# A change to a kernel

A Trainium2 kernel in raw Bass. Each change is traced through the code before it is run; then its result is given, and at the end why.

## The inputs

From the reference program:

~~~python
D_MODEL = 1024
BATCH = 1
SEQ = 512
DEPTH = 2
DEC_BATCH = 1
DEC_SEQ = 32
PAST_LEN = 512
CHUNK = 64
N_RET_HEADS = 4
RET_DK = 128
RET_DV = 256
RET_ROPE_THETA = 10000.0
N_DIFF_HEADS = 8
DIFF_HD = 64
DIFF_ROT = DIFF_HD // 4
ROPE_THETA = 500000.0
Q_BLOCK = 128
D_FF = 2816
CONV_W = 3
EPS = 1e-6
RET_QK = N_RET_HEADS * RET_DK
RET_V = N_RET_HEADS * RET_DV
DIFF_W = N_DIFF_HEADS * 2 * DIFF_HD
SPLITS = (RET_QK, RET_QK, RET_V, RET_V, DIFF_W, DIFF_W, DIFF_W, D_MODEL, D_MODEL)
IN_W = sum(SPLITS)
kernel_name = 'hybrid_retention_diffattn_streaming_step'
_drawn_inputs = setup_inputs
def setup_inputs(seed: int = 0) -> dict:
    key = jax.random.key(seed)
    ks = jax.random.split(key, 24)
    def nrm(k, shape, scale):
        return jax.random.normal(k, shape, jnp.float32) * scale
    return {
        'x_prompt': nrm(ks[0], (BATCH, SEQ, D_MODEL), 1.0),
        'x_sample': nrm(ks[1], (DEC_BATCH, DEC_SEQ, D_MODEL), 1.0),
        'cache_k': nrm(ks[2], (DEPTH, DEC_BATCH, PAST_LEN, N_DIFF_HEADS, 2 * DIFF_HD), 1.0),
        'cache_v': nrm(ks[3], (DEPTH, DEC_BATCH, PAST_LEN, N_DIFF_HEADS, 2 * DIFF_HD), 1.0),
        'state_ret': nrm(ks[4], (DEPTH, DEC_BATCH, N_RET_HEADS, RET_DK, RET_DV), 0.5),
        'state_conv': nrm(ks[5], (DEPTH, DEC_BATCH, CONV_W - 1, 2 * D_FF), 1.0),
        'norm1_g': 1.0 + nrm(ks[6], (DEPTH, D_MODEL), 0.05),
        'w_in': nrm(ks[7], (DEPTH, D_MODEL, IN_W), D_MODEL ** -0.5),
        'ret_norm_g': 1.0 + nrm(ks[8], (DEPTH, RET_DV), 0.05),
        'q_norm_g': 1.0 + nrm(ks[9], (DEPTH, DIFF_HD), 0.05),
        'k_norm_g': 1.0 + nrm(ks[10], (DEPTH, DIFF_HD), 0.05),
        'lambda_q1': nrm(ks[11], (DEPTH, DIFF_HD), 0.1),
        'lambda_k1': nrm(ks[12], (DEPTH, DIFF_HD), 0.1),
        'lambda_q2': nrm(ks[13], (DEPTH, DIFF_HD), 0.1),
        'lambda_k2': nrm(ks[14], (DEPTH, DIFF_HD), 0.1),
        'diff_norm_g': 1.0 + nrm(ks[15], (DEPTH, 2 * DIFF_HD), 0.05),
        'w_branch_a': nrm(ks[16], (DEPTH, RET_V, D_MODEL), RET_V ** -0.5),
        'w_branch_b': nrm(ks[17], (DEPTH, DIFF_W, D_MODEL), DIFF_W ** -0.5),
        'w_out': nrm(ks[18], (DEPTH, D_MODEL, D_MODEL), D_MODEL ** -0.5),
        'norm2_g': 1.0 + nrm(ks[19], (DEPTH, D_MODEL), 0.05),
        'w_up': nrm(ks[20], (DEPTH, D_MODEL, 2 * D_FF), D_MODEL ** -0.5),
        'conv_w': nrm(ks[21], (DEPTH, CONV_W, 2 * D_FF), CONV_W ** -0.5),
        'conv_b': nrm(ks[22], (DEPTH, 2 * D_FF), 0.02),
        'w_down': nrm(ks[23], (DEPTH, D_FF, D_MODEL), D_FF ** -0.5),
    }
def setup_inputs(seed=0):
    import zlib
    import numpy as np
    out = dict(_drawn_inputs(seed))
    spreads = {}
    factors = {'conv_b': 2.787}
    for name, (base, spread) in spreads.items():
        noise = np.random.default_rng([zlib.crc32(name.encode()), seed]).standard_normal(out[name].shape)
        drawn = base * np.exp(spread * noise) if base else spread * noise
        out[name] = __import__('jax').numpy.asarray(drawn.astype(out[name].dtype))
    for name, factor in factors.items():
        out[name] = (out[name] * factor).astype(out[name].dtype)
    return out
~~~

## The kernel

This version passes the check below. Parts that the changes do not touch are left out, as marked.

~~~python
from contextlib import ExitStack, contextmanager
import numpy as np
import concourse.bass as bass
from concourse import mybir
F32 = mybir.dt.float32
F32R = mybir.dt.float32r
ALU = mybir.AluOpType
ACT = mybir.ActivationFunctionType
AX = mybir.AxisListType.X
ds = bass.ds
P = 128
DEPTH = 2
D_MODEL = 1024
SEQ = 512
DEC = 32
PAST = 512
TOK = SEQ + DEC
HALF = TOK // 2
NT = SEQ // P
TILES = NT + 1
ROWS = [P] * NT + [DEC]
RET_HEADS, RET_DK, RET_DV = 4, 128, 256
DIFF_HEADS, DIFF_HD, DIFF_ROT = 8, 64, 16
HW = 2 * DIFF_HD
CHUNK = 64
D_FF = 2816
EPS = 1e-6
KC = D_MODEL // P
UC = 256
# ... lines 30 to 32 left out
FT = D_FF // P
FB = FT // 2
DOWN = [[4, 4, 3], [3, 3, 3, 2]]
GP = TOK + 2
NEG = -1.0e30
NVEC = 19
ORDER = [("N", 1), ("D", 4), ("R", 2), ("M", 1), ("F", 2)]
def shape_tables():
    f = np.float32
    pos = np.zeros((P, TILES), f)
    for m in range(NT):
        pos[:, m] = m * P + np.arange(P)
    pos[:DEC, NT] = PAST + np.arange(DEC)
    def rope(half, theta):
        inv = (f(theta) ** (-np.arange(half, dtype=f) / f(half))).astype(f)
        ang = (pos[:, :, None] * inv).astype(f)
        return np.cos(ang).astype(f), np.sin(ang).astype(f)
    rc, rs = rope(RET_DK // 2, 10000.0)
    dc, dsn = rope(DIFF_ROT // 2, 500000.0)
    log_g = np.log1p(-np.exp2(-5.0 - np.arange(RET_HEADS, dtype=f))).astype(f)
    ks = f(RET_DK ** -0.5)
    rel = np.arange(SEQ, dtype=f)[None, :] - np.arange(P, dtype=f)[:, None]
    decay = np.where(rel[:, None, :] >= 0, np.exp(log_g[None, :, None] * np.maximum(rel, 0)[:, None, :]), 0) * ks
    zeta = np.zeros((P, TILES, RET_HEADS), f)
    for m in range(NT):
        zeta[:, m] = np.exp(log_g * (SEQ - 1.0 - pos[:, m:m + 1])) * ks
    zeta[:DEC, NT] = np.exp(log_g * (DEC - 1.0 - np.arange(DEC, dtype=f)[:, None])) * ks
    xi = np.exp(log_g[:, None] * (np.arange(DEC, dtype=f) + 1.0))
    lam = [0.8 - 0.6 * np.exp(-0.3 * l) for l in range(DEPTH)]
    small = np.concatenate([
        np.eye(P, dtype=f), rc.reshape(P, -1), rs.reshape(P, -1), dc.reshape(P, -1), dsn.reshape(P, -1),
        zeta.reshape(P, -1), np.broadcast_to(xi.reshape(1, -1), (P, RET_HEADS * DEC)),
        np.broadcast_to(np.exp(log_g * f(DEC))[None], (P, RET_HEADS)),
        np.broadcast_to(np.array([[lam[0], lam[1], 1 - lam[0], 1 - lam[1]]]), (P, 4))], axis=1)
    return small.astype(f), np.ascontiguousarray(decay.astype(f).reshape(P, RET_HEADS * SEQ))
# ... lines 68 to 81 left out
class Stream:
    def __init__(self, eng, name, known, seen, handles):
        self.e, self.known, self.seen, self.handles = eng, known, seen, handles
# ... lines 85 to 88 left out
        self.last = None
# ... lines 90 to 99 left out
        self.phase, self.here, self.last, self.waited = phase, {}, None, {}
# ... lines 101 to 113 left out
        self.last = None
# ... lines 115 to 117 left out
    def at(self, sem, key=None, k=None):
        if k is None:
            k = self.known.keys[(self.phase, sem, key)] if self.known else 1
        k = max(k, self.waited.get(sem, k))
        if sem in self.pending and k > self.waited[sem]:
            self.settle()
        self.waited[sem] = k
        self.pending.add(sem)
        if self.known is None:
            return self.handles(sem), 1
        c = self.known
        if self.phase == "P":
            return self.handles(sem), k
        value = c.per.get("P", {}).get(sem, 0) + k
        if self.phase == "end":
            return self.handles(sem), value + DEPTH * c.layer(sem)
        value += c.start(self.phase).get(sem, 0)
        if c.layer(sem):
            value = self.layer * c.layer(sem) + value
        each = c.per.get(self.phase, {}).get(sem, 0)
        if self.index is not None and each:
            value = self.index * each + value
        return self.handles(sem), value
    def own(self):
        sem, k = self.last or (self.step, self.here.get(self.step, 0))
        return self.at(sem, k=k)
    def up(self, sem, key=None, n=1):
        self.pending.clear()
        self.here[sem] = self.here.get(sem, 0) + n
        if key is not None:
            assert (self.phase, sem, key) not in self.seen.keys, (self.phase, sem, key)
            self.seen.keys[(self.phase, sem, key)] = self.here[sem]
        if n == 1:
            self.last = (sem, self.here[sem])
        return self.handles(sem), n
    def note(self, sem, key):
        self.seen.keys[(self.phase, sem, key)] = self.here[sem]
    def settle(self):
        self.e.sem_inc(self.handles("settled"), 1)
        self.pending.clear()
# ... lines 158 to 160 left out
def program(nc, A, known):
    seen = Counts()
    handles = {}
    ctx = ExitStack()
    with ctx:
# ... lines 166 to 169 left out
        def sb(name, shape, dt=F32, stack=ctx):
            return stack.enter_context(nc.sbuf_tensor(name, shape, dt))
        x = sb("x", [P, TILES, D_MODEL])
        hl1 = sb("hl1", [P, KC, 2, TOK], F32R)
        xs = sb("xs", [P, KC, 2, DEC], F32R)
# ... lines 175 to 178 left out
        small = sb("small", [P, nsmall])
        at = 0
        def take(n):
            nonlocal at
            at += n
            return small[:, at - n:at]
        ident = take(P)
# ... lines 186 to 188 left out
        dsin = take(TILES * 8).rearrange("p (m d) -> p m d", m=TILES)
        zeta = take(TILES * 4).rearrange("p (m h) -> p m h", m=TILES)
# ... lines 191 to 199 stand in the diff
        mhalf = sb("mhalf", [P, 60])
        ss = sb("ss", [P, 60])
# ... lines 202 to 205 left out
        odif = sb("odif", [P, TILES, D_MODEL])
# ... lines 207 to 209 left out
        mer = sb("mer", [P, KC, TOK], F32, mix)
        with ExitStack() as s:
            qz = sb("qz", [P, 2, 2 * TOK], F32, s)
            kdT = sb("kdT", [P, 2, TOK], F32, s)
            vd = sb("vd", [P, TILES, UC], F32, s)
            rawq = sb("rawq", [P, TILES, UC], F32, s)
            rawk = sb("rawk", [P, TILES, UC], F32, s)
            prob = sb("prob", [P, 2, 1024], F32, s)
            aT = sb("aT", [P, 2, SEQ], F32, s)
# ... lines 219 to 224 left out
            nmax = sb("nmax", [P, 2, 2], F32, s)
# ... lines 226 to 247 left out
        with ExitStack() as s:
            xn = sb("xn", [P, TILES, D_MODEL], F32, s)
        with ExitStack() as s:
            act = sb("act", [P, FB, 2, GP], F32R, s)
            acts = sb("acts", [P, FB, 2, DEC], F32R, s)
            up = sb("up", [P, 2, 2, GP + 2], F32, s)
            ca = sb("ca", [P, 2, GP], F32, s)
            th = sb("th", [P, GP], F32, s)
# ... lines 256 to 258 left out
        ps = ctx.enter_context(nc.psum_tensor("ps", [P, 4096], F32))
        BANK = dict(mm0=0, mm1=512, s0=1024, s0b=1536, s1=2048, s1b=2560, t=3072, o=3584)
        UP_BANKS = (("mm0", "mm1", "t", "o"), ("s0", "s1", "s0b", "s1b"))
        NORM_BANKS = ("mm0", "t", "s0", "s1")
        DOWN_BANKS = ("mm0", "mm1", "s0", "s0b", "s1")
        def pv(bank, rows, n, off=0):
            return ps[0:rows, BANK[bank] + off:BANK[bank] + off + n]
# ... lines 266 to 299 left out
        def cache_load(S, e, l, i, hh, name):
            src = A[f"cache_{name}"][ds(l, 1), 0, :, ds(i * 2 + hh, 1), :].rearrange("a (c p) h d -> p (a c h) d", p=P)
# ... lines 302 to 307 left out
        def sync_program(S):
            e = S.e
            def load_unit(j, what):
                e.wait_ge(*S.at("w_ready", k=j - 2))
                slot = f"raw{j % 2}"
                if isinstance(what, tuple):
                    nk, src = what
                    v = src.rearrange("a (c p) n -> p (a c) n", p=P)
                    r = raw[:, j % 2, 0:nk * 512].rearrange("p (c n) -> p c n", c=nk)
                    cut = [(0, nk - 1), (nk - 1, nk)]
# ... lines 318 to 320 left out
                r = raw[:, j % 2, :].rearrange("p (c n) -> p c n", c=KC)
                if len(what) == 2:
                    for c0, n, src in what:
                        e.dma_start(r[:, :, c0:c0 + n], src.rearrange("a (c p) n -> p (a c) n", p=P)).then_inc(*S.up(slot, n=16))
                else:
# ... lines 326 to 348 stand in the diff
                        us = units(phase, l, i)
                        assert len(us) == UNITS[phase]
                        if phase == "D":
                            for j, what in enumerate(us):
                                load_unit(j, what)
                                if j == 1:
                                    e.wait_ge(*S.at("o_ready", k=0))
                                    e.wait_ge(*S.at("t_ready", k=0))
                                    e.wait_ge(*S.at("pool_step", k=0))
# ... lines 358 to 395 left out
        def pool_program(S):
            e = S.e
            def lo(phase, j):
                n = prep_len(phase, j)
                s = j % 2
                e.wait_ge(*S.at("hi_ready", k=j)) if phase != "P" else e.wait_ge(*S.at("hi_ready", ("hi", 0)))
                e.tensor_tensor(wlo[:, s, 0:n], raw[:, s, 0:n], whi[:, s, 0:n].bitcast(F32), ALU.subtract).then_inc(*S.up("w_ready", ("lo", j)))
            def power(n, key, at=0):
                e.wait_ge(*S.at("dve_step", ("ms", key)))
                e.tensor_tensor(rstd[:, at:at + n], ms[:, at:at + n], mhalf[:, at:at + n], ALU.pow).then_inc(
                    *S.up("pool_step", ("rstd", key)))
            S.prime("w_ready", 2)
            S.prime("pool_step", 1)
            e.memset(mhalf[:, :], -0.5).then_inc(*S.up("pool_step"))
            lo("P", 0)
# ... lines 411 to 416 stand in the diff
                    power(20, "q")
# ... lines 418 to 439 left out
        def pe_program(S):
            e = S.e
            free = {}
            def acquire(bank, act=0, dve=0):
                if bank not in free:
                    free[bank] = {"act": 0, "dve": 0, "last": ("act", "dve")}
                b = free[bank]
                for who in b["last"]:
                    e.wait_ge(*S.at(f"{who}_free_{bank}", k=b[who]))
                b["last"] = tuple(w for w, n in (("act", act), ("dve", dve)) if n)
                b["act"] += act
                b["dve"] += dve
# ... lines 452 to 457 left out
            def ready(ins, *keys):
                ins.then_inc(*S.up("mm_ready", keys[0]))
                for k in keys[1:]:
                    S.note("mm_ready", k)
            def chunk_ready(c):
                e.wait_ge(*S.at(f"dve_free_{NORM_BANKS[c % 4]}", k=0 if c >= 4 else -1))
            def t_tile(j, col, half, X, act=0, dve=0, bank=None, chunk=None):
# ... lines 465 to 467 left out
                for c in range(KC):
                    w0 = c * UC + col * P
                    hi, lo = (X[:, c, v, half * HALF:(half + 1) * HALF] for v in (0, 1))
# ... lines 471 to 475 left out
                    ins = e.matmul(out, wl, hi, start=False, stop=(c == KC - 1))
                keys = [("T", j, col, half)] + ([("end", j)] if col and half else [])
                ready(ins, *keys)
            def n_tile(j, m, X, XS, act=0, dve=0, chunk=None):
                bank = mm_bank()
                acquire(bank, act, dve)
                if m < NT:
                    out = pv(bank, P, UC)
                    for c in range(KC):
                        hi, lo = (X[:, c, v, m * P:(m + 1) * P] for v in (0, 1))
                        wh, wl = (w[:, j % 2, c * UC:(c + 1) * UC] for w in (whi, wlo))
# ... lines 487 to 490 left out
                        ins = e.matmul(out, lo, wh, start=False, stop=(c == KC - 1))
                    ready(ins, ("N", j, m))
                else:
                    out = pv(bank, 2 * DEC, UC)
                    for c in range(KC):
                        st = XS[:, c, :, :].rearrange("p v s -> p (v s)")
                        e.matmul(out, st, whi[:, j % 2, c * UC:(c + 1) * UC], start=(c == 0), stop=False)
                        ins = e.matmul(out, st, wlo[:, j % 2, c * UC:(c + 1) * UC], start=False, stop=(c == KC - 1))
# ... lines 499 to 510 left out
            def feature_transposes(src, bank, key, act, dve):
                acquire(bank, act, dve)
                for m in range(TILES):
                    ins = e.transpose(pv(bank, P, ROWS[m], m * P), src(m), ident[0:ROWS[m], 0:ROWS[m]])
                ins.then_inc(*S.up("s_ready", key))
            def norm(key):
                acquire("mm1")
                acquire("o")
                acquire("s0b")
                acquire("s1b")
                for c in range(KC):
                    if c == 0:
                        e.wait_ge(*S.at("act_step", ("xn", key)))
                        e.wait_ge(*S.at("dve_step", ("xn", key)))
                    feature_transposes(lambda m: xn[0:ROWS[m], m, c * P:(c + 1) * P], NORM_BANKS[c % 4], ("norm", c), 1, 1)
            S.prime("mm_ready", 1)
            S.prime("pe_step", 1)
# ... lines 528 to 543 stand in the diff
                    norm("n")
                with S.body("D"):
                    start()
                    tile[0] = 0
                    n_unit(0, hl1, xs, before=lambda m: e.wait_ge(*S.at("act_step", k=0)) if m == NT else None, chunk=chunk_ready)
                    def cached_keys(hh):
                        e.wait_ge(*S.at(f"cache_k{hh}", "in"))
                        acquire("t", act=1)
                        for c in range(NT):
                            ins = e.transpose(pv("t", P, P, c * P), kc_n[:, c, :], ident)
                        ins.then_inc(*S.up("t_ready", ("kc", hh)))
# ... lines 555 to 569 left out
                    def scores(n):
                        hh, ib = steps[n]
                        bank = f"s{n % 2}"
                        if ib < NT:
# ... lines 574 to 582 left out
                            for c in range(2):
                                o = c * (TOK + DEC) + ib * P
                                ins = e.matmul(pv(bank, P, keys, c * 512), qz[:, hh, o:o + P], kdT[:, hh, 0:keys],
                                               start=True, stop=True)
                        else:
                            acquire(bank, act=1)
                            e.wait_ge(*S.at("act_free_t", ("kc", hh)))
                            st = qz[:, hh, SEQ:SEQ + 2 * DEC]
                            e.matmul(pv(bank, 2 * DEC, PAST), st, kcT[:, :], start=True, stop=True)
                            ins = e.matmul(pv(bank, 2 * DEC, DEC, PAST), st, kdT[:, hh, SEQ:TOK], start=True, stop=True)
# ... lines 593 to 742 left out
                with S.body("F"):
# ... lines 744 to 751 left out
                    def conv_rows():
                        acquire("t", dve=1)
                        e.wait_ge(*S.at("dve_step", ("cs", FB - 1)))
                        for q in range(4):
                            ins = e.transpose(pv("t", 2 * FB, P, q * P), cs[:, q, :], ident)
                        ins.then_inc(*S.up("t_ready", "cs"))
                    j = FB
                    for hf in range(2):
                        kc = 0
                        for n, nk in enumerate(DOWN[hf]):
                            e.wait_ge(*S.at("w_ready", k=j))
                            if hf == 0:
                                e.wait_ge(*S.at("act_step", ("acts", n)))
                                e.wait_ge(*S.at("dve_step", ("alo", kc + nk - 1)))
# ... lines 766 to 771 stand in the diff
                                    out = ps[:, m * 512:(m + 1) * 512]
                                    hi, lo = (act[:, kc, v, m * P:(m + 1) * P] for v in (0, 1))
# ... lines 774 to 791 stand in the diff
                            conv_rows()
        SOFF = [0, 512, 896, 1152]
        GATE_AT = (0, 7, 9)
        def act_program(S):
            e = S.e
            def hi(phase, j, part):
                n = prep_len(phase, j)
                s = j % 2
                if part == 0:
                    if phase != "P":
                        if j >= 2:
                            e.wait_ge(*S.at("mm_ready", ("end", j - 2)))
                        else:
                            e.wait_ge(*S.at("mm_ready", k=0))
                    e.wait_ge(*S.at(f"raw{s}", k=32 * (j // 2 + 1) if phase != "P" else 32))
                a, b = (0, n // 2) if part == 0 else (n // 2, n)
                if part == 0:
                    e.activation(whi[:, s, a:b], raw[:, s, a:b], ACT.Copy)
                else:
                    e.activation(whi[:, s, a:b], raw[:, s, a:b], ACT.Copy).then_inc(*S.up("hi_ready", ("hi", j)))
# ... lines 812 to 829 left out
            def norm(key):
# ... lines 831 to 834 left out
                for c in range(KC):
# ... lines 836 to 842 left out
                    S.settle()
                    e.activation(hl1[:, c, 0, :], pv(bank, P, TOK), ACT.Copy, scale=g).then_inc(*S.up(f"act_free_{bank}", ("norm", c)))
                for c in range(4, KC):
                    e.wait_ge(*S.at(f"dve_free_{NORM_BANKS[c % 4]}", ("norm", c)))
                e.wait_ge(*S.own())
                e.activation(xs[:, :, :, :].rearrange("p c v s -> p (c v) s"),
                             hl1[:, :, :, SEQ:TOK].rearrange("p c v s -> p (c v) s"), ACT.Copy).then_inc(*S.up("act_step", key=("xs", key)))
            for b in BANK:
                S.prime(f"act_free_{b}", 1)
            S.prime("act_step", 1)
# ... lines 853 to 869 stand in the diff
                with S.body("D") as p:
                    prev = None
                    t = 0
                    for u, (name, buf) in enumerate((("q", rawq), ("k", rawk), ("v", vd))):
                        for m in range(TILES):
# ... lines 875 to 889 left out
                            if u == 1 and m == 0:
                                e.wait_ge(*S.at("dve_step", ("rest", "q")))
                                e.wait_ge(*S.own())
                                e.activation(prob[:, :, :].rearrange("p a b -> p (a b)")[:, 0:TILES * UC],
                                                rawq[:, :, :].rearrange("p a b -> p (a b)"), ACT.Square).then_inc(*S.up("act_step", key=("sq", "q")))
                            if u == 2 and m == 0:
                                e.wait_ge(*S.at("dve_step", ("rest", "k")))
                                e.wait_ge(*S.at("dve_step", ("ss", "q")))
                                e.wait_ge(*S.own())
# ... lines 899 to 904 stand in the diff
                                                 scale=DIFF_HD ** -0.5).then_inc(*S.up(f"act_free_s{hh}", ("q", hh)))
                    e.wait_ge(*S.at("t_ready", ("kc", 0)))
                    e.activation(kcT[:, :], pv("t", P, PAST), ACT.Copy).then_inc(*S.up("act_free_t", ("kc", 0)))
                    cache_load(S, e, l, p, 1, "k")
                    def gate(tt):
                        bank = f"mm{(15 + tt) % 2}"
                        e.wait_ge(*S.at("mm_ready", ("T", 3, tt // 2, tt % 2)))
                        e.wait_ge(*S.own())
                        S.settle()
# ... lines 914 to 916 left out
                    def exps(n):
# ... lines 918 to 923 left out
                        if ib < NT:
                            k = (ib + 1) * P
                            for c in range(2):
                                src = pv(f"s{b}", P, k, c * 512)
# ... lines 928 to 1119 left out
                with S.body("F") as f:
# ... lines 1121 to 1174 left out
                    hi("F", FB + 1, 0)
                    half_tanh(FB - 1)
                    hi("F", FB + 1, 1)
# ... lines 1178 to 1180 left out
                    for hf in range(2):
                        for n, nk in enumerate(DOWN[hf]):
                            if j > FB:
# ... lines 1184 to 1190 stand in the diff
                    for q in range(2):
                        name = ("state_conv_prompt", "state_conv_sample")[q]
                        for s in range(2):
                            dst = A[name][ds(l, 1), 0, :, ds(f * FB * P + s * D_FF, FB * P)].rearrange(
                                "a t (c p) -> c (a t) p", p=P)
                            e.dma_start(dst, csT[s * FB:(s + 1) * FB, 2 * q:2 * q + 2, :]).then_inc(*S.up("cs_out", ("cs", q, s), n=16))
        def squares(S, e, hh, ib, i):
            r = ROWS[ib]
# ... lines 1199 to 1206 left out
        def dve_program(S):
# ... lines 1208 to 1212 left out
            def norm(key, parts):
# ... lines 1214 to 1218 left out
                for m in (0, 2, 4):
                    r = ROWS[m]
                    e.wait_ge(*S.own())
                    e.tensor_scalar(xn[0:r, m, :], x[0:r, m, :], rstd[0:r, m:m + 1], None, ALU.mult).then_inc(
                        *S.up("dve_step", key=("xn", key) if m == NT else None))
                for c in range(KC):
                    o = c if S.phase == "N" else KC + c
                    bank = NORM_BANKS[c % 4]
                    g = vecs[:, ds(S.layer, 1), o:o + 1].rearrange("p a b -> p (a b)")
                    e.wait_ge(*S.at(f"act_free_{bank}", ("norm", c)))
                    e.wait_ge(*S.own())
                    e.scalar_tensor_tensor(out=hl1[:, c, 1, :], in0=pv(bank, P, TOK), scalar=g, in1=hl1[:, c, 0, :].bitcast(F32),
                                           op0=ALU.mult, op1=ALU.subtract).then_inc(*S.up(f"dve_free_{bank}", ("norm", c)))
            for b in BANK:
                S.prime(f"dve_free_{b}", 1)
# ... lines 1234 to 1242 stand in the diff
                e.tensor_tensor(v[:, 0:2, :], v[:, 0:2, :], v[:, 2:4, :], ALU.mult).then_inc(*S.up("dve_step"))
# ... lines 1244 to 1249 stand in the diff
                e.wait_ge(*S.own())
                e.tensor_tensor(lam[:, l:l + 1], lam[:, l:l + 1], lamc[:, l:l + 1], ALU.subtract).then_inc(*S.up("dve_step"))
                e.wait_ge(*S.own())
# ... lines 1253 to 1264 stand in the diff
                with S.body("N"):
# ... lines 1266 to 1284 stand in the diff
                        e.tensor_tensor(buf, pv(bank, DEC, UC), rest[:, 0:UC], ALU.add).then_inc(*S.up(f"dve_free_{bank}"))
                        e.wait_ge(*S.own())
                        e.memset(rinv[:, 0, 2:3], 0.0).then_inc(*S.up("dve_step", key=("rest", name)))
                    def qk_sums(name):
                        e.wait_ge(*S.at("act_step", ("sq", name)))
                        e.wait_ge(*S.own())
                        e.tensor_reduce(ss[:, 0:20], prob[:, :, :].rearrange("p a b -> p (a b)")[:, 0:TILES * UC].rearrange(
                            "p (g d) -> p g d", d=DIFF_HD), AX, ALU.add).then_inc(*S.up("dve_step", key=("ss", name)))
                        mean(20, DIFF_HD, name)
# ... lines 1294 to 1297 left out
                        e.tensor_tensor(b3, b3, rstd[:, 0:20].unsqueeze(2).broadcast_to([P, 20, DIFF_HD]), ALU.mult).then_inc(*S.up("dve_step"))
                        e.wait_ge(*S.own())
                        e.tensor_tensor(b3, b3, qkg[:, ds(lreg, 1), v, :].broadcast_to([P, 20, DIFF_HD]), ALU.mult).then_inc(*S.up("dve_step"))
# ... lines 1301 to 1307 left out
                        e.tensor_tensor(t1, x2, s, ALU.mult).then_inc(*S.up("dve_step"))
                        e.wait_ge(*S.own())
                        e.tensor_tensor(t2, x1, s, ALU.mult).then_inc(*S.up("dve_step"))
                        e.wait_ge(*S.own())
                        e.tensor_tensor(x1, x1, c, ALU.mult).then_inc(*S.up("dve_step"))
                        e.wait_ge(*S.own())
                        e.tensor_tensor(x2, x2, c, ALU.mult).then_inc(*S.up("dve_step"))
                        e.wait_ge(*S.own())
                        e.tensor_tensor(x1, x1, t1, ALU.subtract).then_inc(*S.up("dve_step"))
                        e.wait_ge(*S.own())
                        e.tensor_tensor(x2, x2, t2, ALU.add).then_inc(*S.up("dve_step", key=("rope", name)))
# ... lines 1319 to 1343 left out
                            e.tensor_reduce(nmax[:, b, :], v[:, :, 0:k], AX, ALU.max, negate=True).then_inc(*S.up("dve_step", key=("max", n)))
                        else:
                            e.wait_ge(*S.own())
                            e.tensor_reduce(nmax[0:2 * DEC, b, 0:1], pv(f"s{b}", 2 * DEC, TOK), AX, ALU.max, negate=True).then_inc(*S.up("dve_step", key=("max", n)))
# ... lines 1348 to 1358 left out
                            e.scalar_tensor_tensor(out=rinv[:, n % 4, 2:3], in0=sums[:, b, 0:1], scalar=lam[:, ds(lreg, 1)], in1=rinv[:, n % 4, 1:2], op0=ALU.mult, op1=ALU.mult).then_inc(*S.up("dve_step"))
                            e.wait_ge(*S.own())
                            e.scalar_tensor_tensor(out=prob[:, b, 0:k], in0=prob[:, b, 512:512 + k], scalar=rinv[:, n % 4, 2:3], in1=prob[:, b, 0:k], op0=ALU.mult, op1=ALU.add).then_inc(*S.up("dve_step", key=("a", n)))
# ... lines 1362 to 1365 left out
                            e.tensor_tensor(rinv[0:r, n % 4, 2:3], rinv[0:r, n % 4, 0:1], sgn[:, ds(lreg, 1)], ALU.mult).then_inc(*S.up("dve_step"))
                            e.wait_ge(*S.own())
                            e.tensor_scalar(prob[0:r, b, 0:TOK], prob[0:r, b, 0:TOK], rinv[0:r, n % 4, 2:3], None, ALU.mult).then_inc(*S.up("dve_step", key=("a", n)))
# ... lines 1369 to 1413 left out
                        e.tensor_tensor(t1, x2, s, ALU.mult).then_inc(*S.up("dve_step"))
                        e.wait_ge(*S.own())
                        e.tensor_tensor(t2, x1, s, ALU.mult).then_inc(*S.up("dve_step"))
                        e.wait_ge(*S.own())
                        e.tensor_tensor(x1, x1, c, ALU.mult).then_inc(*S.up("dve_step"))
                        e.wait_ge(*S.own())
                        e.tensor_tensor(x2, x2, c, ALU.mult).then_inc(*S.up("dve_step"))
                        e.wait_ge(*S.own())
                        e.tensor_tensor(x1, x1, t1, ALU.subtract).then_inc(*S.up("dve_step"))
                        e.wait_ge(*S.own())
                        e.tensor_tensor(x2, x2, t2, ALU.add).then_inc(*S.up("dve_step", key=("rope", hh)))
                        e.wait_ge(*S.own())
                        e.tensor_tensor(kz[:, :, :], rk[:, :, P:2 * P], zeta[:, :, ds(head, 1)].broadcast_to([P, TILES, P]), ALU.mult).then_inc(*S.up("dve_step", key=("kz", hh)))
# ... lines 1427 to 1429 left out
                        e.tensor_tensor(qx[:, :], qrT[:, SEQ:TOK], xi[:, ds(head, 1), :].rearrange("p a b -> p (a b)"), ALU.mult).then_inc(*S.up("dve_step", key=("qx0", hh)))
# ... lines 1431 to 1502 left out
                            e.tensor_tensor(v, v, rs, ALU.mult).then_inc(*S.up("dve_step", key=("odif", q) if m == NT else None))
# ... lines 1504 to 1510 left out
                        e.tensor_tensor(v, v, rs, ALU.mult).then_inc(*S.up("dve_step", key=("oret", "done") if m == NT else None))
# ... lines 1512 to 1549 left out
                            e.scalar_tensor_tensor(out=mer[:, c, h0:h0 + HALF], in0=mer[:, c, h0:h0 + HALF], scalar=0.5, in1=tb[:, c, h0:h0 + HALF], op0=ALU.mult, op1=ALU.add).then_inc(*S.up("dve_step", key=("mer", j, t)))
                            e.wait_ge(*S.at("act_step", ("mhi", j, t)))
                            e.wait_ge(*S.own())
                            e.scalar_tensor_tensor(out=hl2[:, c, 1, h0:h0 + HALF], in0=mer[:, c, h0:h0 + HALF], scalar=0.5, in1=hl2[:, c, 0, h0:h0 + HALF].bitcast(F32), op0=ALU.mult, op1=ALU.subtract).then_inc(*S.up("dve_step", key=("lo", "mer", t) if u == 3 and t >= 2 else None))
# ... lines 1554 to 1563 left out
                                e.tensor_tensor(v, v, rest[:, 0:UC], ALU.add).then_inc(*S.up("dve_step", key=("rest", j)))
# ... lines 1565 to 1568 left out
                with S.body("F") as f:
# ... lines 1570 to 1580 left out
                    for j in range(FB):
# ... lines 1582 to 1596 left out
                                    e.scalar_tensor_tensor(out=ca[:, 0, :], in0=up[:, b, 0, v:v + GP], scalar=w(2 + v, 0), in1=ca[:, 0, :], op0=ALU.mult, op1=ALU.add).then_inc(*S.up("dve_step"))
# ... lines 1598 to 1608 left out
                        e.wait_ge(*S.at("act_step", ("th", j)))
                        e.wait_ge(*S.own())
                        e.scalar_tensor_tensor(out=ca[:, 1, :], in0=th[:, :], scalar=1.0, in1=ca[:, 1, :], op0=ALU.add, op1=ALU.mult).then_inc(*S.up("dve_step"))
                        if j:
                            e.wait_ge(*S.at("act_step", ("ahi", j - 1)))
                        e.wait_ge(*S.own())
                        e.scalar_tensor_tensor(out=af[:, :], in0=ca[:, 1, :], scalar=0.5, in1=ca[:, 0, :], op0=ALU.mult, op1=ALU.mult).then_inc(*S.up("dve_step", key=("af", j)))
                        e.wait_ge(*S.at("act_step", ("ahi", j)))
# ... lines 1617 to 1623 stand in the diff
                            e.wait_ge(*S.at("mm_ready", ("down", hf, m)))
                            if m == NT:
                                e.wait_ge(*S.at("act_free_s1", ("rest", "down", hf, NT)))
                                e.wait_ge(*S.own())
                                e.tensor_tensor(v, v, rest[:, 0:512], ALU.add).then_inc(*S.up("dve_step", key=("drest", hf)))
                            e.wait_ge(*S.own())
                            e.tensor_tensor(v, v, ps[0:r, m * 512:(m + 1) * 512], ALU.add).then_inc(*S.up(f"dve_free_{bank}", ("down", hf, m)))
                        if hf == 0:
# ... lines 1632 to 1638 left out
        with nc.Block() as block:
# ... lines 1640 to 1650 left out
                act_program(Stream(e, "act", known, seen, sem))
            @block.vector
# ... lines 1653 to 1671 stand in the diff
        tensors = {n: nc.dram_tensor(f"in_{n}_dram", a.shape, F32, kind="ExternalInput").ap() for n, a in arrays.items()}
        for n, s in _OUTS:
            tensors[n] = nc.dram_tensor(f"out_{n}_dram", s, F32, kind="ExternalOutput").ap()
        counts = program(nc, tensors, counts)
    r = run_bass_kernel_spmd(nc, [{f"in_{n}_dram": a for n, a in arrays.items()}], core_ids=[0])
    return tuple(r.results[0][f"out_{n}_dram"] for n, _ in _OUTS)
~~~

## The check

Each version is built for the chip and then run in the instruction-level simulator with its race detector on. The run must end, and the outputs must be finite and agree with the reference within bounds. A version can fail by a data race, a semaphore race, a deadlock, NaN or inf, wrong values, a read of memory that it has not written, or a refusal by the build. The simulator fills memory that was never written with NaN and refuses most reads of bytes that still belong to an earlier tile.

## Change 1, to the kernel above

~~~diff
--- before.py
+++ after.py
@@ -191,9 +191,10 @@
         xi = take(4 * DEC).rearrange("p (h i) -> p h i", h=4)
         g32 = take(4)
         lamc = take(4)
-        vecs = sb("vecs", [P, DEPTH, NVEC])
-        conv = sb("conv", [P, DEPTH, 6, 2 * FT])
-        qkg = sb("qkg", [P, DEPTH, 2, DIFF_HD])
+        par = sb("par", [P, DEPTH, NVEC + 12 * FT + 2 * DIFF_HD])
+        vecs = par[:, :, 0:NVEC]
+        conv = par[:, :, NVEC:NVEC + 12 * FT].rearrange("p l (v c) -> p l v c", v=6)
+        qkg = par[:, :, NVEC + 12 * FT:].rearrange("p l (v d) -> p l v d", v=2)
         lam = sb("lam", [P, DEPTH])
         sgn = sb("sgn", [2 * DEC, DEPTH])
         gd = sb("gd", [P, DEPTH])
@@ -326,23 +327,9 @@
                     v = what[0][2].rearrange("a (c p) n -> p (a c) n", p=P)
                     for a in (0, KC // 2):
                         e.dma_start(r[:, a:a + KC // 2, :], v[:, a:a + KC // 2, :]).then_inc(*S.up(slot, n=16))
-            e.dma_start(small[:, :], A["tab_small"]).then_inc(*S.up("tables", "small", n=16))
-            for m in range(NT):
-                e.dma_start(x[:, m, :], A["x_prompt"][0, m * P:(m + 1) * P, :]).then_inc(*S.up("x_in", n=16))
-            e.dma_start(x[0:DEC, NT, :], A["x_sample"][0]).then_inc(*S.up("x_in", "x", n=16))
-            pr = th
-            for l in range(DEPTH):
-                o = l * NVEC
-                for r0, n, name in ((0, KC, "norm1_g"), (KC, KC, "norm2_g"), (2 * KC, 2, "ret_norm_g"), (18, 1, "diff_norm_g")):
-                    e.dma_start(pr[o + r0:o + r0 + n, 0:P], A[name][l].rearrange("(c p) -> c p", p=P)).then_inc(*S.up("params", n=16))
-                for v, src in enumerate([A["state_conv"][l, 0, 0], A["state_conv"][l, 0, 1], A["conv_w"][l, 0],
-                                         A["conv_w"][l, 1], A["conv_w"][l, 2], A["conv_b"][l]]):
-                    e.dma_start(xn[0:2 * FT, l, v * P:(v + 1) * P], src.rearrange("(c p) -> c p", p=P)).then_inc(*S.up("params", n=16))
-                for v, name in enumerate(("q_norm_g", "k_norm_g")):
-                    e.dma_start(qkg[:, l, v, :], A[name][l].partition_broadcast(P)).then_inc(*S.up("params", n=16))
-                for v, name in enumerate(("lambda_q1", "lambda_q2", "lambda_k1", "lambda_k2")):
-                    e.dma_start(prob[:, l, v * DIFF_HD:(v + 1) * DIFF_HD], A[name][l].partition_broadcast(P)).then_inc(*S.up("params", n=16))
-            S.note("params", "all")
+            e.dma_start(prob[:, :, 0:4 * DIFF_HD], A["lambdas"]).then_inc(*S.up("lambdas", "in", n=16))
+            e.dma_start(small[:, :], A["tab_small"]).then_inc(*S.up("tables", "in", n=16))
+            e.dma_start(par[:, :, :], A["params"]).then_inc(*S.up("params", "in", n=16))
             with S.layers() as l:
                 for phase, _ in ORDER:
                     with S.body(phase) as i:
@@ -411,6 +398,20 @@
             with S.layers() as l:
                 with S.body("N"):
                     power(5, "n")
+                    for s in ("mm_ready", "act_step", "dve_step"):
+                        e.wait_ge(*S.at(s, k=0))
+                    S.settle()
+                    e.memset(rawq[:, NT, :], 0.0).then_inc(*S.up("pool_step"))
+                    e.memset(rawk[:, NT, :], 0.0).then_inc(*S.up("pool_step"))
+                    e.memset(odif[:, NT, :], 0.0).then_inc(*S.up("pool_step"))
+                    e.memset(nmax[:, :, :], 0.0).then_inc(*S.up("pool_step"))
+                    e.wait_ge(*S.at("s_ready", ("norm", KC - 1)))
+                    e.wait_ge(*S.own())
+                    S.settle()
+                    e.memset(qz[DIFF_HD:P, :, 0:TOK], 0.0).then_inc(*S.up("pool_step"))
+                    e.wait_ge(*S.own())
+                    S.settle()
+                    e.memset(qz[0:DIFF_HD, :, TOK:2 * TOK], 0.0).then_inc(*S.up("pool_step"))
                 with S.body("D") as p:
                     lo("D", 1)
                     lo("D", 2)
@@ -528,16 +529,7 @@
             S.prime("o_ready", 1)
             S.prime("t_ready", 1)
             S.prime("s_ready", 1)
-            e.wait_ge(*S.at("tables", "small"))
-            e.wait_ge(*S.at("params", "all"))
-            n = DEPTH * NVEC
-            e.transpose(pv("t", P, n), th[0:n, 0:P], ident[0:n, 0:n])
-            for l in range(DEPTH):
-                for v in range(6):
-                    o = (l * 6 + v) * 2 * FT
-                    ins = e.transpose(ps[:, BANK[f"s{l}"] + v * 2 * FT:BANK[f"s{l}"] + (v + 1) * 2 * FT],
-                                      xn[0:2 * FT, l, v * P:(v + 1) * P], ident[0:2 * FT, 0:2 * FT])
-            ins.then_inc(*S.up("pe_step", "params"))
+            e.wait_ge(*S.at("tables", "in"))
             with S.layers():
                 with S.body("N"):
                     start()
@@ -766,6 +758,14 @@
                             for q in range(nk):
                                 last = kc == FB - 1
                                 wh, wl = (w[:, j % 2, q * 512:(q + 1) * 512] for w in (whi, wlo))
+                                if kc == 0:
+                                    acquire(DOWN_BANKS[NT], act=1, dve=1)
+                                st = acts[:, kc, :, :].rearrange("p v s -> p (v s)")
+                                out = ps[0:2 * DEC, 2048:2560]
+                                e.matmul(out, st, wh, start=(kc == 0), stop=False)
+                                ins = e.matmul(out, st, wl, start=False, stop=last)
+                                if last:
+                                    ready(ins, ("down", hf, NT))
                                 for m in range(NT):
                                     if kc == 0:
                                         acquire(DOWN_BANKS[m], dve=1)
@@ -774,18 +774,11 @@
                                     e.matmul(out, hi, wh, start=(kc == 0), stop=False)
                                     e.matmul(out, hi, wl, start=False, stop=False)
                                     ins = e.matmul(out, lo, wh, start=False, stop=last)
+                                    end = [("end", j)] if q == nk - 1 and m == NT - 1 else []
                                     if last:
-                                        ready(ins, ("down", hf, m))
-                                if kc == 0:
-                                    acquire(DOWN_BANKS[NT], act=1, dve=1)
-                                st = acts[:, kc, :, :].rearrange("p v s -> p (v s)")
-                                out = ps[0:2 * DEC, 2048:2560]
-                                e.matmul(out, st, wh, start=(kc == 0), stop=False)
-                                ins = e.matmul(out, st, wl, start=False, stop=last)
-                                if last:
-                                    ready(ins, ("down", hf, NT), ("end", j))
-                                elif q == nk - 1:
-                                    ready(ins, ("end", j))
+                                        ready(ins, ("down", hf, m), *end)
+                                    elif end:
+                                        ready(ins, *end)
                                 kc += 1
                             j += 1
                         if hf == 0:
@@ -853,17 +846,20 @@
             for s in ("kv_out", "st_out0", "st_out1", "cs_out"):
                 S.prime(s, 16)
             S.prime("hi_ready", 1)
-            e.wait_ge(*S.at("raw0", k=32))
-            hi("P", 0, 0)
-            hi("P", 0, 1)
-            e.wait_ge(*S.at("x_in", "x"))
-            e.wait_ge(*S.at("dve_step", "ones"))
             for m in range(TILES):
+                src = A["x_prompt"][0, m * P:(m + 1) * P, :] if m < NT else A["x_sample"][0]
+                e.dma_start(x[0:ROWS[m], m, :], src).then_inc(*S.up(f"x_in{m}", "x", n=16))
+            e.wait_ge(*S.at("dve_step", "lamp"))
+            e.activation(aT[:, 0, 0:2 * DEPTH], aT[:, 0, 8:8 + 2 * DEPTH], ACT.Exp).then_inc(*S.up("act_step", key="lexp"))
+            for m in range(TILES):
+                e.wait_ge(*S.at(f"x_in{m}", "x"))
                 for hf in range(2):
                     squares_of_x(m, hf * 512, 512, qz[:, 0, 0:512], 40 + 2 * m + hf, None)
-            S.note("act_step", "ssq")
-            e.wait_ge(*S.at("dve_step", "lamp"))
-            e.activation(aT[:, 0, 0:2 * DEPTH], aT[:, 0, 8:8 + 2 * DEPTH], ACT.Exp).then_inc(*S.up("act_step", key="lexp"))
+                if m == 1:
+                    e.wait_ge(*S.at("raw0", k=32))
+                    hi("P", 0, 0)
+                    hi("P", 0, 1)
+            e.wait_ge(*S.at("params", "in"))
             with S.layers() as l:
                 with S.body("N"):
                     norm("n")
@@ -899,6 +895,7 @@
                                 e.activation(prob[:, :, :].rearrange("p a b -> p (a b)")[:, 0:TILES * UC],
                                                 rawk[:, :, :].rearrange("p a b -> p (a b)"), ACT.Square).then_inc(*S.up("act_step", key=("sq", "k")))
                             if u == 2 and m == 2:
+                                e.wait_ge(*S.at("pool_step", k=0))
                                 for hh in range(2):
                                     e.wait_ge(*S.at("s_ready", ("q", hh)))
                                     e.activation(qz[0:DIFF_HD, hh, 0:TOK], pv(f"s{hh}", DIFF_HD, TOK), ACT.Copy,
@@ -1184,7 +1181,7 @@
                                 prep("F", j + 1)
                             j += 1
                         rest_copy("s1", ("down", hf, NT), ("drest", 0) if hf else None, 512)
-                        for m in range(TILES):
+                        for m in (NT, 0, 1, 2, 3):
                             e.wait_ge(*S.at(f"dve_free_{DOWN_BANKS[m]}", ("down", hf, m)))
                             squares_of_x(m, hf * 512, 512, th[:, 0:512], 40 + 2 * m + hf, None)
                     e.wait_ge(*S.at("dve_free_t", "cs"))
@@ -1234,9 +1231,7 @@
             S.prime("dve_step", 1)
             e.memset(ss[:, :], 1.0).then_inc(*S.up("dve_step"))
             e.memset(ssr[:, :, :], 1.0).then_inc(*S.up("dve_step", key="ones"))
-            e.wait_ge(*S.at("params", "all"))
-            e.wait_ge(*S.at("tables", "small"))
-            e.wait_ge(*S.at("x_in", "x"))
+            e.wait_ge(*S.at("lambdas", "in"))
             for l in range(DEPTH):
                 v = prob[:, l, 0:4 * DIFF_HD].rearrange("p (a b) -> p a b", a=4)
                 e.wait_ge(*S.own())
@@ -1244,6 +1239,8 @@
                 e.wait_ge(*S.own())
                 e.tensor_reduce(aT[:, 0, 8 + 2 * l:10 + 2 * l], v[:, 0:2, :], AX, ALU.add).then_inc(*S.up("dve_step", key="lamp" if l == DEPTH - 1 else None))
             e.wait_ge(*S.at("act_step", "lexp"))
+            e.wait_ge(*S.at("tables", "in"))
+            e.wait_ge(*S.at("params", "in"))
             for l in range(DEPTH):
                 e.wait_ge(*S.own())
                 e.tensor_tensor(lam[:, l:l + 1], aT[:, 0, 2 * l + 1:2 * l + 2], aT[:, 0, 2 * l:2 * l + 1], ALU.subtract).then_inc(*S.up("dve_step"))
@@ -1253,12 +1250,7 @@
                 e.memset(sgn[0:DEC, l:l + 1], 1.0).then_inc(*S.up("dve_step"))
                 e.wait_ge(*S.own())
                 e.tensor_copy(sgn[DEC:2 * DEC, l:l + 1], lam[0:DEC, l:l + 1]).then_inc(*S.up("dve_step"))
-            e.wait_ge(*S.at("pe_step", "params"))
             for l in range(DEPTH):
-                e.wait_ge(*S.own())
-                e.tensor_copy(vecs[:, l, :], pv("t", P, NVEC, l * NVEC)).then_inc(*S.up("dve_step"))
-                e.wait_ge(*S.own())
-                e.tensor_copy(conv[:, l, :, :].rearrange("p a b -> p (a b)"), pv(f"s{l}", P, 12 * FT)).then_inc(*S.up("dve_step"))
                 e.wait_ge(*S.own())
                 e.tensor_tensor(gd[:, l:l + 1], vecs[:, l, 18:19], lamc[:, 2 + l:3 + l], ALU.mult).then_inc(*S.up("dve_step"))
             with S.layers() as l:
@@ -1266,19 +1258,9 @@
                     e.wait_ge(*S.at("act_step", k=0))
                     e.wait_ge(*S.at("pool_step", k=0))
                     norm("n", 2)
-                    for s in ("mm_ready", "s_ready", "act_step"):
-                        e.wait_ge(*S.at(s, k=0))
-                    e.wait_ge(*S.at("s_ready", ("norm", KC - 1)))
-                    e.wait_ge(*S.at("act_step", ("xs", "n")))
-                    e.wait_ge(*S.own())
-                    e.memset(qz[DIFF_HD:P, :, 0:TOK], 0.0).then_inc(*S.up("dve_step"))
-                    e.memset(qz[0:DIFF_HD, :, TOK:2 * TOK], 0.0).then_inc(*S.up("dve_step"))
-                    e.memset(rawq[:, NT, :], 0.0).then_inc(*S.up("dve_step"))
-                    e.memset(rawk[:, NT, :], 0.0).then_inc(*S.up("dve_step"))
-                    e.memset(odif[:, NT, :], 0.0).then_inc(*S.up("dve_step"))
-                    e.memset(nmax[:, :, :], 0.0).then_inc(*S.up("dve_step"))
                 with S.body("D") as p:
                     lreg = l
+                    e.wait_ge(*S.at("pool_step", k=0))
                     def sample_sum(buf, bank, key, name):
                         e.wait_ge(*S.at(f"act_free_{bank}", ("rest",) + key))
                         e.wait_ge(*S.own())
@@ -1617,7 +1599,7 @@
                         e.wait_ge(*S.own())
                         e.tensor_tensor(act[:, j, 1, :], af[:, :], act[:, j, 0, :].bitcast(F32), ALU.subtract).then_inc(*S.up("dve_step", key=("alo", j)))
                     for hf in range(2):
-                        for m in range(TILES):
+                        for m in (NT, 0, 1, 2, 3):
                             bank = DOWN_BANKS[m]
                             r = ROWS[m]
                             v = x[0:r, m, hf * 512:(hf + 1) * 512]
@@ -1653,19 +1635,32 @@
             def _(e):
                 dve_program(Stream(e, "dve", known, seen, sem))
     return seen
-_INS = ["x_prompt", "x_sample", "cache_k", "cache_v", "state_ret", "state_conv", "norm1_g", "w_in", "ret_norm_g",
-        "q_norm_g", "k_norm_g", "lambda_q1", "lambda_k1", "lambda_q2", "lambda_k2", "diff_norm_g", "w_branch_a",
-        "w_branch_b", "w_out", "norm2_g", "w_up", "conv_w", "conv_b", "w_down"]
+_INS = ["x_prompt", "x_sample", "cache_k", "cache_v", "state_ret", "w_in", "w_branch_a", "w_branch_b", "w_out", "w_up",
+        "w_down"]
 _OUTS = [("y_prompt", (1, SEQ, D_MODEL)), ("y_sample", (1, DEC, D_MODEL)),
          ("new_k_prompt", (DEPTH, 1, SEQ, DIFF_HEADS, HW)), ("new_v_prompt", (DEPTH, 1, SEQ, DIFF_HEADS, HW)),
          ("state_ret_prompt", (DEPTH, 1, RET_HEADS, RET_DK, RET_DV)), ("state_conv_prompt", (DEPTH, 1, 2, 2 * D_FF)),
          ("new_k_sample", (DEPTH, 1, DEC, DIFF_HEADS, HW)), ("new_v_sample", (DEPTH, 1, DEC, DIFF_HEADS, HW)),
          ("state_ret_sample", (DEPTH, 1, RET_HEADS, RET_DK, RET_DV)), ("state_conv_sample", (DEPTH, 1, 2, 2 * D_FF))]
+def lay_out(inputs):
+    arrays = {n: np.ascontiguousarray(inputs[n]) for n in _INS}
+    def columns(a):
+        return a.reshape(DEPTH, -1, P).transpose(2, 0, 1)
+    def copies(*names):
+        a = np.concatenate([inputs[n] for n in names], axis=1)
+        return np.broadcast_to(a[None], (P,) + a.shape)
+    conv = [inputs["state_conv"][:, 0, 0], inputs["state_conv"][:, 0, 1], inputs["conv_w"][:, 0], inputs["conv_w"][:, 1],
+            inputs["conv_w"][:, 2], inputs["conv_b"]]
+    vectors = [inputs[n] for n in ("norm1_g", "norm2_g", "ret_norm_g", "diff_norm_g")]
+    arrays["params"] = np.ascontiguousarray(
+        np.concatenate([columns(a) for a in vectors + conv] + [copies("q_norm_g", "k_norm_g")], axis=2))
+    arrays["lambdas"] = np.ascontiguousarray(copies("lambda_q1", "lambda_q2", "lambda_k1", "lambda_k2"))
+    arrays["tab_small"], arrays["tab_decay"] = shape_tables()
+    return arrays
 def kernel(**inputs):
     import concourse.bacc as _bacc
     from concourse.bass_utils import run_bass_kernel_spmd
-    arrays = {n: np.ascontiguousarray(inputs[n]) for n in _INS}
-    arrays["tab_small"], arrays["tab_decay"] = shape_tables()
+    arrays = lay_out(inputs)
     counts = None
     for _ in range(2):
         nc = _bacc.Bacc("TRN2", target_bir_lowering=False, num_devices=1)
~~~

### Trace

1. Hunks in order.
- `vecs`, `conv`, `qkg` become views of one SBUF tensor `par`.
- Sync: three loads (`prob` part, `small`, `par`) replace the many; `x` leaves this queue.
- Pool, phase N: six memsets arrive from DVE.
- PE prologue: parameter transposes go.
- PE, F: the sample tile in bank s1 is issued before the four prompt tiles; `("end", j)` moves.
- ACT prologue: loads `x` on `x_in0..4`, reordered; ACT, D: a `pool_step` wait.
- ACT and DVE tails of F walk `(NT, 0, 1, 2, 3)`.
- DVE: new prologue waits, copies and memsets removed, a `pool_step` wait in D.
- Host: `lay_out`.

2. Does `par` match its source? Vectors give 8+8+2+1 = 19 columns, conv 6×44 = 264 = 12×22, gains 2×64 = 128, so 411 per layer. `columns` yields `[P, DEPTH, n]` by `transpose(2, 0, 1)`, so column c, partition p is element c·128+p, as `"(c p) -> c p"` plus the transpose gave. The order is state 0, state 1, w0, w1, w2, bias, as before. Gains come last, from 283. `lambdas` is q1, q2, k1, k2, each 64, and `v[:, 0:2]*v[:, 2:4]` pairs q1 with k1. Shape (128, 2, 256) equals `prob[:, :, 0:256]`. Values agree.

3. Can views be indexed by `ds(S.layer, 1)`? `xi[:, ds(head, 1), :].rearrange("p a b -> p (a b)")` already does so on a view of `small`. For `vecs` the merge has a=b=1, and stride 19 versus 1 was accepted; stride 411 is the same case. Offsets are multiples of 4 bytes. SBUF use is unchanged: 19+264+128 words per layer either way.

4. Who reads `par` and `small`, and after what? DVE waits `("tables","in")` and `("params","in")` before `lam` and `gd`. ACT waits `("params","in")` before `norm`, whose scale is a `vecs` column. PE waits tables before using `ident`. Each load has its own semaphore with one increment of 16, so no wait can be met by another load's partial count, which is the hazard the Trainium skill's DMA page describes.

5. `x` readers. ACT waits `x_in{m}` before each `squares_of_x`. DVE lost its `x_in` wait, but N opens with `act_step` k=0, the total of the prologue's increments, which includes the last square of m=4. DVE's first read of `x` is thus after all five loads. Columns written are 40..49 of `ss`; the earlier memset to 1.0 precedes `"lamp"` on DVE, which ACT waits for. The removed wait on `"ones"` is therefore covered.

6. Is there a cycle in the prologue? Sync issues lambdas; DVE computes `lamp`; ACT does Exp and gives `lexp`; DVE continues. ACT at m=1 waits `raw0` 32, issued by sync in the layer loop, where `load_unit(0)` waits `w_ready` k=-2, met by the prime of 2. Sync's own start does not need ACT until j=1. Pool's `lo("P", 0)` waits `hi_ready`, which ACT gives after two tiles. No loop. After `hi`, `own()` is the `hi_ready` pair, which ACT itself raised on its last instruction.

7. PSUM in the prologue: banks t, s0, s1 were written by PE and read by DVE. Both sides are gone, and `pe_step` `"params"` lost its only printed waiter. `xn` and `th` are no longer staging areas.

8. Pool memsets against aliases. In the D stack qz takes bytes 0–8704, kdT to 13056, vd to 18176, rawq to 23296, rawk to 28416. `xn` is 20480 bytes and its stack starts no higher than D's. `rawq[:, NT, :]` begins at 18176+4096 = 22272, past `xn` even with equal bases. So the early four memsets do not meet the `xn` writes running in N. `qz` may overlap `xn`; its memsets wait `s_ready` `("norm", 7)`, the last transposes reading `xn`.

9. Do they meet the previous phase? Layer 1 N follows F. F's `act`, `acts` are read by PE; `mm_ready` k=0 includes the last `("down",1,3)`. DVE's last uses of `up` and `ca` precede its `dve_free_*` adds, which ACT waits on before the squares that raise the `act_step` total. In layer 0, `prob`, `aT` and the junk in `qz` are covered by `act_step` and `dve_step` k=0. One gap: `csT` is read by the `cs_out` DMAs, and nothing printed in N waits for them. The address of `csT` and the buffers before `nmax` are left out, as is the head of ACT's `norm`; DVE's old memset printed no such wait either. The overlap stays unknown.

10. Readers after the memsets. DVE opens D with `pool_step` k=0, all of N's Pool increments including both `qz` ones. It writes `rawq[0:32, NT]` only after that. ACT's Square over all `rawq` waits `("rest","q")` from DVE, so it follows too. ACT's writes to `qz[0:64, hh, 0:TOK]` follow its new wait. PE reads `qz` after ACT. `nmax` is touched by DVE after its wait, and `odif` by ACT after its own new wait.

11. What did DVE's removed waits also order? `s_ready`, `mm_ready` k=0 and `act_step`: Pool waits `s_ready` and `mm_ready` before its last memset, so DVE inherits them at D. `("xs","n")` guarded ACT's read of `hl1`; no printed D line on DVE writes `hl1`. Do the Pool memsets need PSUM or an illegal partition? They start at 0 and 64 in SBUF, legal. Successive ones touch disjoint bytes, so the skill's warning about Q7 cores does not bite.

12. F reorder. First trip kc=0: `acquire("s1", act=1, dve=1)`, two matmuls to 2048:2560, then banks mm0, mm1, s0, s0b at m·512. These are five distinct banks, so each `start` clears only its own. `acts` chunk n and `alo` are waited at the head of n. For hf=0 with nk 4,4,3: kc=3 has q=3, and m=3 carries `("end", 11)`. At kc=10, NT is ready first, then 0,1,2, then 3 with `("end", 13)`. For hf=1 (3,3,3,2) the same holds. No key is issued twice, and end is on the last reader of `whi`/`wlo`.

13. Consumers: ACT `rest_copy` waits `("down",hf,NT)`; DVE takes NT first, waits `act_free_s1`, adds `rest`, frees s1, then 0..3. PE's hf=1 begins by acquiring s1, which DVE frees first. ACT's hf=1 `rest_copy` needs `("drest",0)`, given early. ACT squares wait in the same order NT,0,1,2,3. No inversion. The first write to `th` follows a DVE add issued after DVE's last read of `th`, with an own-wait between. While s1 is read, PE writes other banks.

14. Do other users need removed inputs? The deleted names appear in no remaining printed access; `cache_load` uses kept ones. Left-out lines cannot be checked.

15. Weighing: no certain fault found. The riskiest new access is Pool's memset of `qz` over space shared with `xn`, closed by `e.wait_ge(*S.at("s_ready", ("norm", KC - 1)))` before it and `pool_step` k=0 after it. What remains is an alias with an outstanding `csT` store in unseen layout, which would be a data race. The forecast is a pass.

Verdict before the run: it passes the check (chance of passing: 80 in 100).

### Result

The version passed the check.

## Why change 1 passed

A near version failed with a data race:

~~~text
RaceCondition: Serialization hazard (Pool instruction with Q7 core 4 writing SBUF partitions 64-79 then Pool instruction with Q7 core 0 writing SBUF partitions 64-79): the earlier instruction is Pool instruction #12 and engine Pool is only synchronized with Pool instructions through #8 when the current instruction issues; two Q7 cores both reading, or both writing, the same 16 SBUF partitions at the same time can corrupt data and hang the Pool engine (seen on trn2 hardware). Make the Pool engine wait for the earlier instruction's completion before it issues the current one.
Earlier instruction:
[cut]
~~~

From that version to this one:

~~~diff
--- before.py
+++ after.py
@@ -401,4 +401,5 @@
                     for s in ("mm_ready", "act_step", "dve_step"):
                         e.wait_ge(*S.at(s, k=0))
+                    S.settle()
                     e.memset(rawq[:, NT, :], 0.0).then_inc(*S.up("pool_step"))
                     e.memset(rawk[:, NT, :], 0.0).then_inc(*S.up("pool_step"))
@@ -406,5 +407,9 @@
                     e.memset(nmax[:, :, :], 0.0).then_inc(*S.up("pool_step"))
                     e.wait_ge(*S.at("s_ready", ("norm", KC - 1)))
+                    e.wait_ge(*S.own())
+                    S.settle()
                     e.memset(qz[DIFF_HD:P, :, 0:TOK], 0.0).then_inc(*S.up("pool_step"))
+                    e.wait_ge(*S.own())
+                    S.settle()
                     e.memset(qz[0:DIFF_HD, :, TOK:2 * TOK], 0.0).then_inc(*S.up("pool_step"))
                 with S.body("D") as p:
~~~

The place most easily broken is Pool's run of memsets in phase N. `qz[DIFF_HD:P, :, 0:TOK]` starts at partition 64. `rawq`, `rawk`, `odif` and `nmax` start at 0, as does the last memset, `qz[0:DIFF_HD, :, TOK:2 * TOK]`.

The message states the deciding rule: two Q7 cores both writing the same 16 partitions can corrupt data and hang the engine, so Pool must wait for the earlier instruction. Its pair, core 4 and core 0 both on 64-79, fits cores counted from the operand's start partition. In a start-0 memset over all partitions core 4 has 64-79. In the memset that starts at 64, core 0 has them. Disjoint bytes do not help.

The near version put only the `s_ready` wait before the start-64 memset. That wait says nothing of the completion of Pool's four memsets before it. The message's pair, core 4 then core 0 on 64-79, is likely `nmax` or another start-0 memset followed by the `qz[DIFF_HD:P, ...]` one.

Here `e.wait_ge(*S.own())` before that memset waits for the latest `pool_step` increment, so the start-64 memset issues after the earlier ones complete. The second `S.own()` separates it from the last memset. Those two share no partitions: cores 0-3 hold 64-127 in the first and 0-63 in the second, so the rule in the message does not need that wait. `S.settle()` adds a Pool `sem_inc` after each group of waits.

The trace in hindsight. The forecast was right, but the main risk was closed by a wrong cause. Step 11 is false: "Successive ones touch disjoint bytes, so the skill's warning about Q7 cores does not bite." The hazard goes by 16-partition groups and cores: a memset starting at 64 gives partitions 64-79 to core 0, while a full start-0 memset gives them to core 4. The first of the two `S.own()` waits answers this, and the trace cites neither. Step 15 names the `xn` alias as riskiest, and its closing line, the `s_ready` wait, also stood in the failing version. Recounted, step 2's 411 and step 8's 22272 hold. Step 9's `csT` doubt rested on left-out lines; the simulator run reports no race there, which settles nothing about the chip.

To carry over. When memsets move to Pool and their operands start at different partitions, map each one's Q7 cores from its own start partition, and look for a wait on Pool's own completion between instructions where different cores write the same 16 partitions, even if their bytes are disjoint.
